# A change to a kernel

A Trainium2 kernel in raw Bass. Each change is traced through the code before it is run; then its result is given, and at the end why.

## The inputs

From the reference program:

~~~python
D_MODEL = 1024
BATCH = 1
SEQ = 512
DEPTH = 1
POOL_WINDOWS = (2, 4, 8, 16)
N_POOL_GROUPS = len(POOL_WINDOWS)
POOL_GROUP_DIM = D_MODEL // 8
POOL_WIDTH = N_POOL_GROUPS * POOL_GROUP_DIM
SSD_WIDTH = D_MODEL
SSD_HEAD_DIM = 64
SSD_HEADS = SSD_WIDTH // SSD_HEAD_DIM
SSD_GROUPS = 2
HEADS_PER_GROUP = SSD_HEADS // SSD_GROUPS
SSD_STATE = 128
SSD_CONV = 4
SSD_CHUNK = 128
CONV_DIM = SSD_WIDTH + 2 * SSD_GROUPS * SSD_STATE
MIX_WIDTH = POOL_WIDTH + SSD_WIDTH
IN_PROJ_DIM = POOL_WIDTH + SSD_WIDTH + CONV_DIM + SSD_HEADS
PEER_HEADS = 8
PEER_TOPK = 16
N_KEYS = 128
N_EXPERTS = N_KEYS * N_KEYS
D_KEY = 256
PEER_BLOCK = 128
N_MOD = 6
EPS = 1e-6
N_META = 16
CHUNK = 64
N_PAD = CHUNK - N_META
GLA_HEADS = 4
GLA_DK = 128
GLA_DV = 256
GLA_KEY = GLA_HEADS * GLA_DK
GLA_VAL = GLA_HEADS * GLA_DV
GATE_RANK = 16
GATE_TAU = 16.0
SSM_WIDTH = D_MODEL
SSM_GROUP = 16
SSM_GROUPS = SSM_WIDTH // SSM_GROUP
SSM_STATE = 64
D_FF = 4 * D_MODEL
Q_END = GLA_KEY
def setup_inputs(seed=0):
    out = dict(first_inputs(seed))
    for name, value in second_inputs(seed + 1).items():
        if name != "x":
            out[name + "_2"] = value
    return out
def setup_inputs(seed=0):
    import zlib
    import numpy as np
    out = dict(_drawn_inputs(seed))
    spreads = {}
    factors = {'norm_mix': 4.142,
     'norm_ffn': 4.466,
     'pool_b': 7.705,
     'conv_b': 4.951,
     'ssd_norm': 5.695,
     'a_re_2': 8.0,
     'b_re_2': 3.555,
     'b_im_2': 3.54,
     'c_re_2': 3.595,
     'c_im_2': 3.537,
     'b_glu_2': 4.681}
    for name, (base, spread) in spreads.items():
        noise = np.random.default_rng([zlib.crc32(name.encode()), seed]).standard_normal(out[name].shape)
        drawn = base * np.exp(spread * noise) if base else spread * noise
        out[name] = __import__('jax').numpy.asarray(drawn.astype(out[name].dtype))
    for name, factor in factors.items():
        out[name] = (out[name] * factor).astype(out[name].dtype)
    return out
~~~

## The kernel

This version passes the check below. Parts that the changes do not touch are left out, as marked.

~~~python
import numpy as np
from contextlib import ExitStack, contextmanager
import concourse.bass as bass
from concourse import mybir
F32 = mybir.dt.float32
F32R = mybir.dt.float32r
BF16 = mybir.dt.bfloat16
U32 = mybir.dt.uint32
ALU = mybir.AluOpType
ACT = mybir.ActivationFunctionType
AX = mybir.AxisListType
P = 128
D, T = 1024, 512
# ... lines 14 to 21 left out
META = 16
# ... lines 23 to 49 left out
for _n, _w in [("ident", P), ("causal", P), ("ones", P), ("swap", P), ("iota", P), ("iota16", 16), ("mask64", T2),
# ... lines 51 to 75 left out
NSLOT, SLOT = 4, 2048
# ... lines 77 to 157 left out
def build(nc, io):
    ctx = ExitStack()
    with ctx:
# ... lines 161 to 177 left out
        X = NSLOT * SLOT
        XW = KT * T2
        H = X + XW
        R0 = H + XW
        def reg(off, n, parts=P):
            return A[0:parts, off:off + n]
# ... lines 184 to 187 left out
        def rr(off, n, use="e"):
            o = max(o for w, o in parts_r if w == use and o <= off)
            assert off + n <= o + parts_r[use, o][0]
            return parts_r[use, o][1][:, off - o:off - o + n]
# ... lines 192 to 197 left out
        def bank(b, w=512, parts=P):
            return PS[0:parts, b * 512:b * 512 + w]
# ... lines 200 to 210 left out
        ones = con("ones")
# ... lines 212 to 228 left out
        HST = X
        BTOK = X + 3072
# ... lines 231 to 238 left out
        SC0 = X
# ... lines 240 to 244 left out
        IDXD, IDXU, GSP, DOT, WSP = (X + 128 * n for n in range(5))
        I1T, I2T, GT = (X + 640 + TD * n for n in range(3))
        WB = X + 640
# ... lines 248 to 275 left out
        PROJ = R0
        PQ, PK, PVV, PU = (PROJ + T2 * n for n in (0, 4, 8, 16))
# ... lines 278 to 292 left out
        WW, CS, SSB, S2, MSK = (X + n for n in (0, 1024, 2080, 3136, 3664))
        assert MSK + 528 <= X + XW
        OTOK = SSB
        TT_, V8, YSB, UT = (PROJ + n for n in (0, 1024, 2048, 3072))
        assert UT + 2 * T2 <= PVV
# ... lines 298 to 315 left out
        for o_, size_, use_ in ((XN, T2, "l"), (XH3, T2, "l"), (XH1, T2, "p"), (XH2, T2, "p"), (PVV, T2, "p"),
# ... lines 317 to 392 left out
        def load_stage(sp, name):
# ... lines 394 to 397 left out
            if first:
                for k in range(KT):
                    sp.dma_start(reg(X + k * T, T), io["xT"][k * P:(k + 1) * P, :]).then_inc(S[f"x_in{k}"], 16)
# ... lines 401 to 505 left out
        def _(sp):
# ... lines 507 to 627 left out
            sp.dma_start(A[:, X:X + XW].rearrange("p (k t) -> p k t", k=KT)[:, :, META:T2],
                         io["spill"].rearrange("p (k t) -> p k t", k=KT)).then_inc(S["x_back"], 16)
            load_split(sp, ("glu", "out2", "ff1a", "ff2a", "ff1b", "ff2b"))
            for k in range(KT):
                sp.wait_ge(S["h_end"], S.base("h_end") + k + 1)
                sp.dma_start(io["out"][k * P:(k + 1) * P, :], tok1(X + k * T2)).then_inc(S["stored"], 16)
            sp.wait_ge(S["stored"], S.base("stored") + 16 * KT)
        @block.gpsimd
        def _(pool):
# ... lines 637 to 667 left out
            pool.dma_start(reg(X, KT * T).rearrange("p (k t) -> p k t", k=KT), io["xT"].rearrange("(k p) t -> p k t", p=P))\
# ... lines 669 to 676 left out
            pool.dma_start(io["spill"], reg(X, KT * T)).then_inc(S["spilled"], 16)
# ... lines 678 to 703 left out
            pool.dma_start(A[:, X:X + XW].rearrange("p (k t) -> p k t", k=KT)[:, :, 0:META],
# ... lines 705 to 721 left out
            pool.dma_start(io["spill"].rearrange("p (k t) -> p k t", k=KT),
                           A[:, X:X + XW].rearrange("p (k t) -> p k t", k=KT)[:, :, META:T2]).then_inc(S["x_spilled"], 16)
            lows(4, SPLITS - 4)
        @block.scalar
        def _(act):
# ... lines 727 to 735 left out
            for k in range(KT):
                wait(f"x_in{k}", 16)
                act_(reg(H + k * T, T), reg(X + k * T, T), ACT.Square, "~sq1")
# ... lines 739 to 857 left out
            def x1_square(k):
                wait("bank_free", 4 + tiles["out"] + k + 1)
                act_(reg(H + k * T, T), reg(X + k * T, T), ACT.Square, "~sq3")
# ... lines 861 to 978 left out
            act_(reg(SQM, KT * META).rearrange("p (k t) -> p k t", k=KT),
                 reg(X, XW).rearrange("p (k t) -> p k t", k=KT)[:, :, 0:META], ACT.Square, "~sqm")
# ... lines 981 to 1013 left out
            for m in range(8):
                wait("unit_done", units["in2"] + 4 + m + 1)
                act_(halves(reg(PVV + m * T2, T2)), pair(m % 4), ACT.Copy, "bank_free")
# ... lines 1017 to 1038 left out
            for s in range(32):
# ... lines 1040 to 1059 left out
                if s in GLA_C:
# ... lines 1061 to 1063 left out
                    o = A[:, PVV:PVV + 8 * T2].rearrange("p (m t) -> p m t", m=8)[:, :, t0:t0 + L]
                    act_(o, PS[:, 1536:2560].rearrange("p (m t) -> p m t", m=8), ACT.Copy, "~o_set")
                if s >= 30:
                    if s == 30:
                        wait("o_set", 4)
                    for h in ((0, 1), (2, 3))[s - 30]:
                        act_(A[:, QIN + 2 * h * T2:QIN + (2 * h + 2) * T2].rearrange("p (k t) -> p k t", k=2)[:, :, META:T2],
                             A[:, PVV + 2 * h * T2:PVV + (2 * h + 2) * T2].rearrange("p (k t) -> p k t", k=2)[:, :, META:T2],
# ... lines 1072 to 1116 left out
            for k in range(KT):
                wait("h_mid", k + 1)
                act_(rr(XH3 + k * T2 + META, T, "l"), tok1(X + k * T2), ACT.Identity, "~hn_hi", scale=pr("g_ffn_pre", k))
                act_(tok1(SQ + k * T2), tok1(X + k * T2), ACT.Square, "~sq8")
# ... lines 1121 to 1135 left out
                    weights_hi(tn, "ff2a", i, 2 * j + 2)
                    wait("unit_done", i * 8 + (units["ff2a"] + 2 * j + 2))
                    act_(A[:, bass.ds(i * (4 * T2) + (MO + j * T2 + META), T)], bank(2 * j), ACT.Copy, "bank_free")
                    weights_hi(tn, "ff2a", i, 2 * j + 3)
            ev(tn, "ff1b", 0)
            hidden("ff1b")
            for v in range(8):
                for n in (2 * v + 2, 2 * v + 3):
                    if n < 16:
                        weights_hi(tn, "ff2b", None, n)
                wait("mo_sum", v + 1)
                act_(tok1(SQ + v * T2), tok1(MO + v * T2), ACT.Square, "~sq9")
            wait("ss9", 1)
            act_(RS[:, META:T2], bank(7), ACT.Sqrt, "rt9", scale=1.0 / D)
        @block.tensor
        def _(pe):
            mm = nc.tensor.matmul
            def w_(sem, v):
                pe.wait_ge(S[sem], S.base(sem) + v)
            def tok(off, w=T):
                return lambda k, c0, cw: A[:, off + k * w + c0:off + k * w + c0 + cw]
            def sumsq_tok(src, n, out, sem):
                for k in range(n):
                    last = mm(bank(out), ones, tok1(src + k * T2), start=(k == 0), stop=(k == n - 1))
                last.then_inc(S[sem], 1)
            def sumsq(src, n, w, out, sem, start=True):
                cols = [(0, w)] if w <= 512 else [(0, w // 2), (w // 2, w // 2)]
                for h, (c0, cw) in enumerate(cols):
                    for k in range(n):
                        last = mm(bank(out + h, cw), ones, reg(src + k * w + c0, cw), start=(k == 0), stop=(k == n - 1))
                last.then_inc(S[sem], 1)
            def drained(name):
                pe.wait_ge(S["bank_free"], S.base("bank_free") + 4 + tiles[name] + STAGES[name][0])
            def T_(out, in_, n):
                return nc.tensor.transpose(out, in_, cst[0:n, 0:n])
            pe.wait_ge(S["small_in"], S.base("small_in") + 48)
            def ssd_diag(h):
                pe.wait_ge(S["mdec"], S.base("mdec") + h + 1)
                if h == 8:
                    pe.wait_ge(S["ytok"], S.base("ytok") + 4)
                for c in range(NCH):
                    last = mm(bank(2 + c)[:, (h % 8) * HD:(h % 8 + 1) * HD], reg(MB_ + (h % 2) * T + c * CH, CH),
                              reg(XDT + c * 1024 + h * HD, HD), start=True, stop=True)
                last.then_inc(S["diag_mm"], 1)
            def ssd_row(h):
                if h >= 2:
                    pe.wait_ge(S["dec_e"], S.base("dec_e") + h - 1)
                for c in range(NCH):
                    last = mm(bank(h % 2)[:, c * P:(c + 1) * P], bc(a_col[:, c * 16 + h:c * 16 + h + 1], [P, P]), causal,
                              start=True, stop=True)
                last.then_inc(S["row_mm"], 1)
            def ssd_xs(c):
                pe.wait_ge(S["xdt"], S.base("xdt") + 2 * c)
                for m in range(8):
                    last = T_(bank(m // 4)[:, (m % 4) * P:(m % 4 + 1) * P], reg(CONV + m * T + c * CH, CH), P)
                    if m % 4 == 3:
                        last.then_inc(S["xs_mm"], 1)
            def ssd_state(c):
                pe.wait_ge(S["xdte"], S.base("xdte") + c + 1)
                pe.wait_ge(S["hst"], S.base("hst") + 2 * c)
                for g in range(2):
                    mm(bank(4 + g), reg(BTOK + g * 512 + c * P, P), reg(XDTE + c * 1024 + g * 512, 512), start=True,
                       stop=True).then_inc(S["st_mm"], 1)
            def ssd_off(g, c, b):
                mm(bank(b), reg(CONV + (10 + g) * T + c * CH, CH), reg(HST + (c - 1) * 1024 + g * 512, 512),
                   start=True, stop=True).then_inc(S["yoff_mm"], 1)
            def ssd_back(m, b):
                for c in range(NCH):
                    last = T_(bank(b)[:, c * P:(c + 1) * P], reg(YTOK + c * 512 + m % 4 * P, P), P)
                last.then_inc(S["yt_mm"], 1)
            def pool_mix(g):
                pe.wait_ge(S["pooled"], S.base("pooled") + g + 1)
                pe.wait_ge(S["pool_out"], S.base("pool_out") + g)
                mm(bank(7), reg(PWT + g * P, P), reg(YMIX + g * T, T), start=True, stop=True).then_inc(S["pool_mm"], 1)
            def in_half(v, hf):
                in_part(pe, v, 4 * hf, 4 * hf + 4)
            def square_tok(src, out, sem, k, done):
                w_(sem, k + 1)
                last = mm(bank(out), ones, reg(src + k * T, T), start=(k == 0), stop=(k == 7))
                if k == 7:
# ... lines 1216 to 1221 stand in the diff
                    last = mm(bank(7)[:, c * 16:(c + 1) * 16], reg(H + k * T + c * CH, CH), w16[:, k * 16:(k + 1) * 16],
                              start=(k == 0), stop=(k == 7))
            last.then_inc(S["dt_mm"], 1)
            for v in range(1, 12):
                in_part(pe, v, 0, KT)
                if v == 4:
                    pe.wait_ge(S["a_col"], S.base("a_col") + 1)
                    mm(bank(5)[:, 0:64], causal, a_col, start=True, stop=True)
                    mm(bank(5)[:, 64:128], ones, a_col, start=True, stop=True).then_inc(S["acol_mm"], 1)
            in_half(12, 0)
            in_half(12, 1)
            pe.wait_ge(S["conv_out"], S.base("conv_out") + 12)
            pe.wait_ge(S["acol_set"], S.base("acol_set") + 1)
            for g in range(2):
                for c in range(NCH):
                    last = T_(bank(4 + g)[:, c * P:(c + 1) * P], reg(CONV + (8 + g) * T + c * CH, CH), P)
                last.then_inc(S["btok_mm"], 1)
            for g in range(2):
                for c in range(NCH):
                    last = mm(bank(2 + g)[:, c * P:(c + 1) * P], reg(CONV + (8 + g) * T + c * CH, CH),
                              reg(CONV + (10 + g) * T + c * CH, CH), start=True, stop=True)
                last.then_inc(S["cb_mm"], 1)
            ssd_xs(0)
            ssd_xs(1)
            in_half(13, 0)
            ssd_xs(2)
            ssd_xs(3)
            in_half(13, 1)
            pe.wait_ge(S["btok"], S.base("btok") + 2)
            ssd_state(0)
            in_half(14, 0)
            ssd_state(1)
            in_half(14, 1)
            ssd_state(2)
            in_half(15, 0)
            in_half(15, 1)
            pe.wait_ge(S["xdt"], S.base("xdt") + 8)
            pe.wait_ge(S["cbm"], S.base("cbm") + 2)
            pe.wait_ge(S["hst"], S.base("hst") + 6)
            pe.wait_ge(S["poolw_in"], S.base("poolw_in") + 16)
            for h in range(8):
                ssd_row(h)
                in_half(16 + h // 2, h % 2)
                if h:
                    ssd_diag(h - 1)
                if h >= 4:
                    pool_mix(h - 4)
            ssd_row(8)
            in_half(20, 0)
            ssd_diag(7)
            pe.wait_ge(S["pool_out"], S.base("pool_out") + 4)
            ssd_off(0, 1, 7)
            in_half(20, 1)
            ssd_row(9)
            pe.wait_ge(S["yoff"], S.base("yoff") + 1)
            ssd_off(0, 2, 7)
            in_half(21, 0)
            pe.wait_ge(S["yoff"], S.base("yoff") + 2)
            ssd_off(0, 3, 7)
            pe.wait_ge(S["ytok"], S.base("ytok") + 4)
            ssd_back(0, 7)
            ssd_diag(8)
            ssd_row(10)
            in_half(21, 1)
            pe.wait_ge(S["yt_ready"], S.base("yt_ready") + 1)
            ssd_back(1, 7)
            ssd_diag(9)
            ssd_row(11)
            in_half(22, 0)
            pe.wait_ge(S["yt_ready"], S.base("yt_ready") + 2)
            ssd_back(2, 7)
            ssd_diag(10)
            ssd_row(12)
            in_half(22, 1)
            pe.wait_ge(S["yt_ready"], S.base("yt_ready") + 3)
            ssd_back(3, 7)
            ssd_diag(11)
            ssd_row(13)
            in_half(23, 0)
            ssd_diag(12)
# ... lines 1302 to 1331 left out
            def table_K(u):
# ... lines 1333 to 1335 left out
                for g in range(GP):
                    last = mm(bank(1 + g // 4 * 2, 512, 16)[:, (g % 4) * P:(g % 4 + 1) * P],
# ... lines 1338 to 1354 left out
            def score_0(hh):
# ... lines 1356 to 1360 left out
                last = mm(bank(5 + 2 * (hh // 4 % 2))[:, (hh % 4) * P:(hh % 4 + 1) * P], reg(QT + hh * T, P),
# ... lines 1362 to 1377 left out
            for tb in range(1, 4):
# ... lines 1379 to 1382 left out
                for hh in range(16):
                    last = mm(bank(4 * ((tb - 1) % 2) + hh // 4)[:, (hh % 4) * P:(hh % 4 + 1) * P],
# ... lines 1385 to 1387 left out
            def down_part(raw, hi, b, j0, j1):
                for j in range(j0, j1):
# ... lines 1390 to 1392 left out
                    last = mm(bank(b, TD), w__, rr(b_ + k * TD, TD), start=(j == 0), stop=(j == 23))
# ... lines 1394 to 1397 left out
            def up_unit(b, hi, lo, first=False, final=False):
                for tt_ in range(DT):
                    for n, (w__, x__) in enumerate(((wh(b), hi), (wa(b), hi), (wh(b), lo))):
                        for hf in range(2):
                            last = mm(bank(2 * tt_ + hf), rr(w__ + tt_ * P, P), rr(x__ + hf * 512, 512),
# ... lines 1403 to 1415 left out
            with pe.Fori(0, NGC // NSLOT) as i:
                for x in range(8 * NSLOT):
# ... lines 1418 to 1420 left out
                    for t in range(4):
                        last = mm(bank(u_)[:, t * P:(t + 1) * P], reg(OA + u_ * 512 + t * P, P),
# ... lines 1423 to 1465 left out
            for k in range(KT):
                pe.wait_ge(S["sq5"], S.base("sq5") + k + 1)
                last = mm(bank(7), ones, reg(SQ5 + k * T, T), start=(k == 0), stop=(k == 7))
# ... lines 1469 to 1471 left out
            for k in range(KT):
                last = mm(bank(5, META), ones, reg(SQM + k * META, META), start=(k == 0), stop=(k == 7))
            last.then_inc(S["ssm"], 1)
            for k in range(KT):
                pe.wait_ge(S["sq4"], S.base("sq4") + k + 1)
                last = mm(bank(3), ones, reg(SQ4 + k * T, T), start=(k == 0), stop=(k == 7))
# ... lines 1478 to 1480 left out
            def q_tile(v):
# ... lines 1482 to 1484 left out
                for k in range(KT):
                    if v == 0:
                        pe.wait_ge(S["xn_split"], S.base("xn_split") + k + 1)
                    for n, (w__, x_) in enumerate(((hi, xh1(k)), (hi, xl(k)), (lo, xh1(k)))):
                        last = mm(bank(2 * v), rr(w__ + k * P, P, "l"), x_[:, META:T2], start=(k == 0 and n == 0),
                                  stop=(k == 7 and n == 2))
                last.then_inc(S["unit_done"], 1)
            def gate_heads(m):
                for n in (m, m + 1):
                    b = 5 if n % 2 == 0 else 1
                    for h in range(2):
                        last = mm(bank(b + 2 * h, 264), A[0:16, GUP + n * P:GUP + (n + 1) * P],
# ... lines 1497 to 1501 left out
            for h in range(2):
                for k in range(KT):
                    for n, (w__, x_) in enumerate(((WAH, xh1(k)), (WAH, xl(k)), (WAL, xh1(k)))):
                        last = mm(bank(1 + 2 * h, 264, 16), rr(w__, P, "w")[:, k * 16:(k + 1) * 16],
# ... lines 1506 to 1519 left out
            def half_unit(name, v, hf, rhs):
# ... lines 1521 to 1524 left out
                for k in range(4 * hf, 4 * hf + 4):
                    xh, xl_ = rhs(k)
                    for n, (w__, x_) in enumerate(((hi, xh), (hi, xl_), (lo, xh))):
                        last = mm(bank(v % 2), rr(w__ + k * P, P, "l"), x_[:, META:T2], start=(k == 0 and n == 0),
# ... lines 1529 to 1531 left out
            def gla_scores(c):
                t0, L = GDB[c]
                pe.wait_ge(S["sm"], S.base("sm") + c - 1)
                for h in range(GLH):
                    q, k = h * T2 + t0, h * T2 + t0
                    mm(bank(5)[:, h * P + GC:h * P + L], reg(KIN + k, L), reg(QIN + q + GC, GC), start=True, stop=True)
                    mm(bank(5)[0:GC, h * P + GC:h * P + L], reg(PK + k, GC), reg(PQ + q + GC, GC), start=True, stop=True)
                    last = mm(bank(5)[0:GC, h * P:h * P + GC], reg(KIN + k, GC), reg(QIN + q, GC), start=True, stop=True)
                last.then_inc(S["gla_sc"], 1)
            def gla_turn(c):
# ... lines 1542 to 1546 left out
                for m in range(8):
                    last = T_(PS[0:L, 1536 + m * P:1536 + (m + 1) * P], reg(PVV + m * T2 + t0, L), P)
# ... lines 1549 to 1555 left out
            def gla_b(c):
# ... lines 1557 to 1561 left out
                if c:
                    pe.wait_ge(S["sm"], S.base("sm") + c)
                    pe.wait_ge(S["gla_dec"], S.base("gla_dec") + c)
                    for h in range(GLH):
                        o = PS[:, 1536 + h * DV:1536 + (h + 1) * DV]
                        mm(o, reg(SM + h * P, P), reg(VTOK + h * DV, DV), start=True, stop=False)
                        last = mm(o, reg(PQ + h * T2 + t0, L), reg(ST + h * DV, DV), start=False, stop=True)
                    last.then_inc(S["gla_o"], 1)
                if c < NGD - 1:
                    for h in range(GLH):
                        last = mm(PS[:, 3072 + h * DV:3072 + (h + 1) * DV], reg(KTOK + h * P, P, L),
# ... lines 1573 to 1591 left out
            def s5_S(u):
                pe.wait_ge(S["ww_in"], S.base("ww_in") + 16 * (u + 1))
                pe.wait_ge(S["s5_H"], S.base("s5_H") + u)
                for g in range(GP):
                    last = mm(bank(2 + g // 4)[:, (g % 4) * NB:(g % 4 + 1) * NB], reg(WW + g * P, P),
                              reg(UALL + (u * GP + g) * NB, NB), start=True, stop=True)
                last.then_inc(S["s5_Smm"], 1)
            def s5_Z(u, src, sem, value):
                w_(sem, value)
                for h in range(2):
                    last = mm(bank(2 + h, 264), swap, reg(src + h * 264, 264), start=True, stop=True)
                last.then_inc(S["s5_Zmm"], 1)
            def s5_Y(u):
                pe.wait_ge(S["s5_H"], S.base("s5_H") + u + 1)
                pe.wait_ge(S["v8_in"], S.base("v8_in") + 16 * (u + 1))
                pe.wait_ge(S["T_in"], S.base("T_in") + 16 * SB * (u + 1))
                pe.wait_ge(S["s5_y"], S.base("s5_y") + u)
                ss = SSB + u % 2 * 528
                for g in range(GP):
                    o = bank(4 + g // 4)[0:NBT, (g % 4) * P:(g % 4 + 1) * P]
                    mm(o, reg(UALL + (u * GP + g) * NB + NBM, NBT), reg(TT_ + g * P, P), start=True, stop=False)
                    last = mm(o, reg(ss + g * NB + NBM - 1, NBT), reg(V8 + g * P, P), start=False, stop=True)
                last.then_inc(S["s5_ymm"], 1)
            def s5_YT(u):
                pe.wait_ge(S["s5_y"], S.base("s5_y") + u + 1)
                pe.wait_ge(S["s5_out"], S.base("s5_out") + u)
                for s in range(SB):
                    last = T_(bank(6)[:, s * NBT:(s + 1) * NBT], reg(YSB + s * P, P, NBT), NBT)
                last.then_inc(S["s5_yt"], 1)
            xh2 = lambda k: rr(XH2 + k * T2, T2, "p")
            pe.wait_ge(S["uall_in"], S.base("uall_in") + 16 * SB)
            for s in range(32):
                name, v = half_stage(s)
                if s == 16:
                    pe.wait_ge(S["o_split"], S.base("o_split") + 1)
                    pe.wait_ge(S["bank_free"], S.base("bank_free") + 4 + tiles["ogla"])
                half_unit(name, v, s % 2, (lambda k: (xh1(k), xl(k))) if name == "zs" else
                          (lambda k: (xh2(k), rr(PVV + k * T2, T2, "p"))))
                if s < 2:
                    pe.wait_ge(S["sq6"], S.base("sq6") + 2 * s + 2)
                    for h in (2 * s, 2 * s + 1):
                        sumsq_tok(QIN + 2 * h * T2, 2, 4 + h, "ss6")
                if s in S5_STEP[3]:
                    if s == 3:
                        pe.wait_ge(S["rt6"], S.base("rt6") + 4)
                    s5_Y(S5_STEP[3][s])
                if s in S5_STEP[0]:
                    s5_S(S5_STEP[0][s])
                if s in S5_STEP[1]:
                    u = S5_STEP[1][s]
                    s5_Z(u, SSB + u % 2 * 528, "s5_S", u + 1)
                if s in S5_STEP[4]:
                    s5_YT(S5_STEP[4][s])
                if s in S5_STEP[2]:
                    u = S5_STEP[2][s]
                    s5_Z(u, S2, "s5_w", u + 1)
            drained("ogla")
            pe.wait_ge(S["gs_split"], S.base("gs_split") + 8)
            xhg = lambda k: rr(XH1 + k * T2, T2, "p")
            xh3 = lambda k: rr(XH3 + k * T2, T2, "l")
            split_products(pe, "glu", lambda k: (xhg(k), rr(PU + k * T2, T2, "p")))
            def split_tile(name, t, rhs, ready=None):
                parts = STAGES[name][2]
                for p in range(parts):
                    v = t * parts + p
                    hi, lo = hi_lo(v)
                    pe.wait_ge(S["l_lo"], S.base("l_lo") + su[name] + v + 1)
                    if p == 0 and name == "ff2b" and t >= 4:
                        pe.wait_ge(S["mo_sum"], S.base("mo_sum") + t - 3)
                    elif p == 0:
                        pe.wait_ge(S["bank_free"], S.base("bank_free") + tiles[name] + t + 1)
                    for k in range(KT):
                        if ready:
                            ready(p * KT + k)
                        xh, xl_ = rhs(p * KT + k)
                        for n, (w__, x_) in enumerate(((hi, xh), (hi, xl_), (lo, xh))):
                            last = mm(bank(2 * (t % 4)), rr(w__ + k * P, P, "l"), x_[:, META:T2],
                                      start=(p == 0 and k == 0 and n == 0), stop=(p == parts - 1 and k == 7 and n == 2))
                    last.then_inc(S["unit_done"], 1)
            def square_sum(sem, k, out_sem, first=True):
                w_(sem, k + 1)
                last = mm(bank(7), ones, tok1(SQ + k * T2), start=(first and k == 0), stop=(k == 7))
                if k == 7:
                    last.then_inc(S[out_sem], 1)
            xhm = lambda k: rr(PVV + k * T2, T2, "p")
            for t in range(8):
                split_tile("out2", t, lambda k: (xhm(k), rr(PZG + k * T2, T2, "p")),
                           (lambda k: w_("mixed", k + 1)) if t == 0 else None)
                if t:
# ... lines 1681 to 1686 stand in the diff
                               (lambda k: w_("hn_split", k + 1)) if n == 0 and t == 0 else None)
                    if n == 0 and t == 1:
                        pe.wait_ge(S["rt7"], S.base("rt7") + 1)
                        for k in range(KT):
                            square_sum("sq8", k, "ss8")
                if n:
                    pe.wait_ge(S["e2_set"], S.base("e2_set") + 1)
                    mm(bank(7), ones, tok1(E2), start=True, stop=False)
                for t in range(8):
                    split_tile("ff2" + half, t, lambda k: (rr(FFH + ff(k), T2, "f"), rr(FF + ff(k), T2, "f")),
                               (lambda k: w_("ff_split", 16 * n + k + 1)) if t == 0 else None)
                    if n and t:
                        square_sum("sq9", t - 1, "ss9", False)
            square_sum("sq9", 7, "ss9", False)
        @block.vector
        def _(dve):
            tn = Turn(dve, S, "dve_own")
            do, wait = tn.do, tn.wait
            v = nc.vector
            def tt(out, a, b, op, sem=None):
                do(v.tensor_tensor(out, a, b, op), sem)
            def ts(out, a, s1, s2, op0, op1=None, sem=None):
                do(v.tensor_scalar(out, a, s1, s2, op0, op1) if op1 is not None else
                   v.tensor_scalar(out, a, s1, s2, op0), sem)
            def stt(out, a, s, b, op0, op1, sem=None):
                do(v.scalar_tensor_tensor(out, a, s, b, op0, op1), sem)
            def three(off, a, b=None):
                return reg(off, a * b).rearrange("p (a b) -> p a b", a=a)
            v.memset(tick[:, 0:1], 0.0).then_inc(S["bank_free"], 4)
            v.memset(tick[:, 1:2], 0.0).then_inc(S["g_mm"], GB)
            v.memset(tick[:, 2:3], 0.0).then_inc(S["g_evac"], GB)
            v.memset(tick[:, 3:4], 0.0).then_inc(S["e_g"], 2)
            for m in range(12):
                do(v.memset(reg(XRAW + m * XRW, 4), 0.0), "pads" if m == 11 else None)
            wait("cact", 1)
            def mod_row(n):
                wait(f"ada_in{n % 8}", 16 * (n // 8 + 1))
                do(v.tensor_tensor_reduce(out=reg(CACT + 1024, D), in0=reg(ADA + (n % 8) * 1024, D), in1=reg(CACT, D),
                                          scale=1.0, scalar=0.0, op0=ALU.mult, op1=ALU.add,
                                          accum_out=mod[:, n:n + 1]), "mod_done")
            for n in range(12):
                mod_row(n)
            wait("small_in", 48)
            tt(g_sq, pr("norm_final"), pr("norm_final"), ALU.mult)
            ts(g_sq, g_sq, EPS, None, ALU.add, sem="g_sq")
            wait("rt1", 1)
            do(v.reciprocal(RS[:, 0:T], RS[:, 0:T]))
            for n in range(12, 16):
                mod_row(n)
            b_ada = pr("b_ada")
            tt(mod[:, 0:16], mod[:, 0:16], b_ada[:, 0:16], ALU.add)
            stt(gsc[:, 0:8], mod[:, 8:16], 1.0, pr("norm_mix"), ALU.add, ALU.mult)
            def scaled_x(sem):
                for k in range(KT):
                    tt(reg(H + k * T, T), reg(X + k * T, T), RS[:, 0:T], ALU.mult, "~" + sem)
            scaled_x("xr")
            for n in range(16, 24):
                mod_row(n)
            wait("dtal_in", 16)
            wait("dt_mm", 1)
            tt(dtx.rearrange("p (c h) -> p c h", c=NCH), bank(7, 64).rearrange("p (c h) -> p c h", c=NCH),
               bc(dtal[:, 0:16].unsqueeze(1), [P, NCH, 16]), ALU.add, "dt_x")
            mod_row(24)
            mod_row(25)
            wait("dt_e", 1)
            ts(dt_2, dt_t, 2.0, None, ALU.add)
            do(v.reciprocal(dt_2, dt_2))
            tt(dt_2, dt_2, dt_t, ALU.mult)
            tt(dt_t, dt_2, dt_2, ALU.mult)
            ts(dt_s, dt_t, 2.0 / 17, 2.0 / 15, ALU.mult, ALU.add)
            for n in (13, 11, 9, 7, 5, 3, 1):
                tt(dt_s, dt_s, dt_t, ALU.mult)
                ts(dt_s, dt_s, 2.0 / n, None, ALU.add)
            tt(dt_s, dt_s, dt_2, ALU.mult)
            stt(dtcol, dtx, 0.0, dt_s, ALU.max, ALU.add)
            stt(a_col.rearrange("p (c h) -> p c h", c=NCH), dtcol.rearrange("p (c h) -> p c h", c=NCH), -1.0,
                bc(dtal[:, 16:32].unsqueeze(1), [P, NCH, 16]), ALU.mult, ALU.mult, "a_col")
            def conv(m):
                wait("conv_0", m + 1)
                cw = PAR["conv_w"][0] + 4 * m
# ... lines 1767 to 1981 left out
            def out_tile(n):
                wait("unit_done", units["out"] + n + 1)
                wait("x_again", 16)
                x_ = reg(X + n * T, T)
# ... lines 1986 to 2078 left out
            do(v.tensor_reduce(gsum, g4, AX.X, ALU.add))
# ... lines 2080 to 2174 left out
            xm, xn3 = (reg(o_, XW).rearrange("p (k t) -> p k t", k=KT)[:, :, 0:META] for o_ in (X, XN))
# ... lines 2176 to 2191 left out
            for k in range(KT):
                stt(tok1(X + k * T2), reg(YACC + k * T, T), pr("norm_final", k), reg(SQ4, T), ALU.mult, ALU.mult,
# ... lines 2194 to 2278 left out
            def norm_o(s):
# ... lines 2280 to 2283 left out
                if s in (6, 7):
                    for m in range(4 * (s - 6), 4 * (s - 6) + 4):
                        o = tok1(PVV + m * T2)
                        stt(o, o, pr("gla_norm", m), reg(LAN + m // 2 * T, T), ALU.mult, ALU.mult, FREE if m % 4 < 3 else None)
                if s in (8, 9):
                    if s == 8:
                        wait("bank_free", 4 + tiles["r"] + 8)
                    for m in range(4 * (s - 8), 4 * (s - 8) + 4):
                        o = tok1(PVV + m * T2)
                        tt(o, o, tok1(RR + m * T2), ALU.mult, FREE if m % 4 < 3 else None)
                if s == 10:
                    for k in range(KT):
                        do(v.tensor_copy(rr(XH2 + k * T2 + META, T, "p"), tok1(PVV + k * T2)), FREE if k < 7 else None)
                if s in (11, 12):
                    for k in range(4 * (s - 11), 4 * (s - 11) + 4):
                        tt(rr(PVV + k * T2 + META, T, "p"), tok1(PVV + k * T2), rr(XH2 + k * T2 + META, T, "p").bitcast(F32),
# ... lines 2300 to 2352 left out
            for m in range(8):
# ... lines 2354 to 2358 left out
                hi = rr(PVV + m * T2 + META, T, "p")
# ... lines 2360 to 2364 left out
            def hn_low(k):
                wait("hn_hi", k + 1)
                stt(rr(XN + k * T2 + META, T, "l"), tok1(X + k * T2), pr("g_ffn_pre", k),
# ... lines 2368 to 2372 left out
            for k in range(KT):
# ... lines 2374 to 2376 left out
                x = tok1(X + k * T2)
# ... lines 2378 to 2398 left out
            for k in range(KT):
# ... lines 2400 to 2402 left out
                x = tok1(X + k * T2)
                tt(x, x, tok1(MO + k * T2), ALU.add, "~h_end")
def constants():
# ... lines 2406 to 2412 left out
    put("ones", 1.0)
# ... lines 2414 to 2501 left out
~~~

## The check

Each version is built for the chip and then run in the instruction-level simulator with its race detector on. The run must end, and the outputs must be finite and agree with the reference within bounds. A version can fail by a data race, a semaphore race, a deadlock, NaN or inf, wrong values, a read of memory that it has not written, or a refusal by the build. The simulator fills memory that was never written with NaN and refuses most reads of bytes that still belong to an earlier tile.

## Change 1, to the kernel above

~~~diff
--- before.py
+++ after.py
@@ -1216,6 +1216,8 @@
                     last.then_inc(S[done], 1)
             for k in range(KT):
                 square_tok(H, 7, "sq1", k, "ss1")
+            for n in range(8):
+                mm(bank(1), ones, reg(X, T), start=True, stop=True)
             in_part(pe, 0, 0, KT, lambda k: w_("h_ready", k + 1))
             for c in range(NCH):
                 for k in range(KT):
@@ -1681,6 +1683,8 @@
                     square_sum("sq7", t - 1, "ss7")
             square_sum("sq7", 7, "ss7")
             drained("out2")
+            for n in range(30):
+                mm(bank(1), rr(PVV, P, "p"), rr(PVV, T, "p"), start=True, stop=True)
             for n, half in enumerate("ab"):
                 for t in range(16):
                     split_tile("ff1" + half, t, lambda k: (xh3(k), xl(k)),
~~~

### Trace

1. The diff has two hunks, both in the tensor program.
   - Hunk 1: after the eight `square_tok(H, 7, "sq1", k, "ss1")` calls it adds eight `mm(bank(1), ones, reg(X, T), start=True, stop=True)`. They read `ones` and X[0:512] and write PSUM bank 1. No semaphore is touched.
   - Hunk 2: after `drained("out2")` it adds thirty `mm(bank(1), rr(PVV, P, "p"), rr(PVV, T, "p"), ...)`. They read PVV[0:128] and PVV[0:512] in the "p" view and write bank 1. No semaphore is touched.

2. Hunk 1, operands. `ones` is used the same way by `square_tok`, after `pe.wait_ge(S["small_in"], ... + 48)`. `reg(X, T)` is a [128, 512] slice of A, like `reg(H + k * T, T)`. The output is 512 fp32 columns, 2048 bytes, exactly one bank. Both inputs come from SBUF and the output goes to PSUM, which is legal for TensorE.

3. Hunk 1, is X[0:512] loaded? SP writes it with `.then_inc(S["x_in0"], 16)`. ACT does `wait("x_in0", 16)`, then squares X into H with "~sq1". PE then passes `w_("sq1", 1)` through `w_("sq1", 8)` for k = 0 to 7. The chain DMA, ACT, PE covers the bytes; the full 16 is the count at which, per the Trainium skill's DMA notes, all data has landed.

4. Hunk 1, can X be overwritten while these matmuls read it? `scaled_x` only reads X and writes H. HST = X is a printed reuse of these bytes. State matmuls `ssd_state(c)` come later on PE and post `st_mm`; HST carries their result, so its writes should follow PE work issued after the new reads. BTOK starts at X + 3072, beyond column 512. The Pool reload of X is printed, but its waits are left out. It must follow the HST reads by `ssd_off`, also later on PE, so no printed line lets it run early.

5. Hunk 1, is bank 1 free? Before this point PE has issued only bank 7 matmuls; everything between the small_in wait and the loop is definitions. No unit has been signalled, so no evacuation can be reading bank 1. Later users, such as `ssd_row`, are on the same queue. MATMULs start and complete in program order, as the Trainium skill's PSUM page says. Could the new results leak into a later sum? The body of `in_part` is left out, but every printed product group begins with start=True, which clears the bank's bits. The new group also leaves bank 7's bits alone, since a zero region is a single bank.

6. Hunk 2, is bank 1 free? During out2, `split_tile` writes bank(2 * (t % 4)): t = 0 gives 0, t = 3 gives 6, t = 7 gives 6. The sq7 sum uses bank 7. Earlier users of bank 1 include `half_unit` at bank(v % 2). `drained("out2")` waits for 4 + tiles["out2"] + the stage count, meaning all evacuations counted so far. Afterwards ff1 and ff2 again use banks 0, 2, 4, 6, and sums use 7. Bank 1 has no reader left.

7. Hunk 2, are the columns written? out2 reads `x_[:, META:T2]`, but the new slices begin at column 0. Are PVV[0:16] ever written? Yes: `act_(halves(reg(PVV + m * T2, T2)), pair(m % 4), ACT.Copy, "bank_free")` fills all 528 columns, and GLA output copies rewrite windows of them. The bytes are finite. Columns 16:512 hold the hi half, and PE waited `w_("mixed", 1)` in tile 0. The old head writes precede o_set and o_split, which PE has waited for.

8. Hunk 2, dtype. Both operands are the "p" view, matching each other, and 512 columns stay inside the part starting at PVV with size built from T2. Columns 0:16 were last written through fp32 A rather than the rounded view. Might a builder check object? No printed line shows such a check over aliased views, so this remains the residual risk.

9. Hunk 2, can PVV be overwritten during the reads? SQ is written while out2 still reads PVV, so it lies elsewhere. XH3 lies apart from PVV. If FF overlaps PVV, its writes wait for ff1 units, which PE issues after the thirty matmuls. The exact offsets are left out.

10. Weighing: bank 1 is only scratch in both places and no semaphore count moves. The riskiest new access is the "p" view of PVV columns 0:16, closed for contents by the full-width Copy into `reg(PVV + m * T2, T2)`. A pass is expected.

Verdict before the run: it passes the check (chance of passing: 85 in 100).

### Result

The version read memory that it had not written, or went out of bounds.

~~~text
RuntimeError: Attempt to read data for sbuf tensor p_r20864_116 (id: 82) accessed memory that's potentially conflicting with
  - arena_49 (line 166, 
~~~

## Trying a fix

Step 8 names the fault. `p_r20864_116` is the "p" view at PVV: 8192 + 2 * 4224 + 8 * 528 = 20864. `arena_49`, with line 166, is likely A, last writer of columns 0:16. Hunk 2 reads both operands from column 0; they must start at META, as out2's do.

~~~diff
--- before.py
+++ after.py
@@ -1685,5 +1685,5 @@
             drained("out2")
             for n in range(30):
-                mm(bank(1), rr(PVV, P, "p"), rr(PVV, T, "p"), start=True, stop=True)
+                mm(bank(1), rr(PVV + META, P, "p"), rr(PVV + META, T, "p"), start=True, stop=True)
             for n, half in enumerate("ab"):
                 for t in range(16):
~~~

Columns 16:528 are what out2 already reads through this view after `mixed`, so both operands avoid the arena's columns. The slice ends at PVV + T2 and fits where the vector program takes `rr(PVV + m * T2 + META, T, "p")`. No count or space changes. The remaining risk is a left-out write that reuses PVV once out2 is done, before the thirty matmuls finish; the printed order makes that unlikely. Chance of passing: 88 in 100.

The patched version passed the check.

The run confirms that starting both operands at `PVV + META` cures the refused read; the patched version was not run on a chip. The patch likely only quiets the check: the columns it drops held finite bytes, and no printed line reads the result. All thirty matmuls and their widths stay, no wait is added, and only the 16 leading columns are given up as operands. Naming A as the arena rested on a left-out line, as the try's "likely" says. Hunk 1 ran only together with hunk 2.

## Why change 1 failed

The check decides the case: it refuses most reads of bytes that still belong to another tensor, even where their values are finite. Before the change, the printed TensorE reads through this view took `x_[:, META:T2]`, inside what `hi = rr(PVV + m * T2 + META, T, "p")` gives it.

On a chip both names are the same bytes, holding finite copies, and no printed line reads the added result in bank 1, so likely only the checker objects (not run).

The trace in hindsight. Step 7 found the right columns and then closed on "The bytes are finite", a test of contents and not of which tensor the bytes belong to. Step 8 raised the right question but left it as a residual risk, on the ground that "No printed line shows such a check over aliased views". The check's own text states one: it "refuses most reads of bytes that still belong to an earlier tile". Setting the start of the printed "p" writes, META, beside the start of the new read, 0, shows the gap. Step 10 then offered the full-width Copy as the closing line, though that Copy goes through `reg`, the arena.

Step 5 holds for the printed groups: `square_sum("sq9", ...)` has no start of its own, but its group is opened by the E2 product with start=True. The body of `in_part` is not printed, as that step says. The patched version still writes bank 1 in both hunks and passed, so bank 1 was not the problem.

To carry over. When an added read goes through an aliased view of shared memory, compare its first and last column with the range last written through that same view; for most reads a finite value last written under another name does not satisfy this check.
